# A change to a kernel

A Trainium2 kernel in Tile. Each change is traced through the code before it is run; then its result is given, and at the end why.

## The inputs

From the reference program:

~~~python
D_MODEL = 1024
BATCH = 1
SEQ = 256
DEPTH = 2
HEAD_DIM = 64
A_HEADS = 8
A_KV_HEADS = 2
A_GROUP = A_HEADS // A_KV_HEADS
A_WINDOW = 128
A_BLOCK = 128
A_BAND_BLOCKS = 3
B_HEADS = 8
GRID_W = 64
B_MAX_ROWS = 8
B_WIN_C = 16
B_QBLOCK_C = 16
B_KBAND_C = 32
FFN_HIDDEN = -(-8 * D_MODEL // (3 * 256)) * 256
ROPE_THETA = 10000.0
EPS = 1e-6
NEG = -1e30
A_Q_W = A_HEADS * HEAD_DIM
A_KV_W = A_KV_HEADS * HEAD_DIM
B_W = B_HEADS * HEAD_DIM
IN_WIDTHS = [A_Q_W, A_KV_W, A_KV_W, B_W, B_W, B_W, D_MODEL, D_MODEL]
IN_COLS = sum(IN_WIDTHS)
IN_SPLITS = np.cumsum(IN_WIDTHS)[:-1].tolist()
N_HEADS_A = 8
HEAD_DIM_A = 64
D_A = N_HEADS_A * HEAD_DIM_A
ATTN_PATTERNS = ((128, 1), (512, 4), (2048, 16))
ATTN_BLOCK = 128
NUM_BUCKETS = 32
MAX_DISTANCE = 2048
N_HEADS_M = 4
HEAD_DIM_M = 128
D_M = N_HEADS_M * HEAD_DIM_M
CONV_K = 4
MLSTM_CHUNK = 128
P_IN = 3 * D_A + 2 * D_M
D_FF = 2816
N_EXPERTS = 8
TOP_K = 2
D_FF_E = 3584
N_DENSE = (DEPTH + 1) // 2
N_MOE = DEPTH // 2
def setup_inputs(seed=0):
    out = dict(first_inputs(seed))
    for name, value in second_inputs(seed + 1).items():
        if name != "x":
            out[name + "_2"] = value
    return out
def setup_inputs(seed=0):
    import zlib
    import numpy as np
    out = dict(_drawn_inputs(seed))
    spreads = {}
    factors = {'attn_norm_g': 7.415,
     'q_norm_a': 8.0,
     'k_norm_a': 8.0,
     'sink_a': 8.0,
     'q_norm_b': 8.0,
     'k_norm_b': 8.0,
     'rel_bias_b': 2.836,
     'rel_bias_2': 3.507,
     'b_gate_2': 8.0,
     'conv_b_2': 8.0,
     'm_norm_g_2': 25.453,
     'router_b_2': 8.0}
    for name, (base, spread) in spreads.items():
        noise = np.random.default_rng([zlib.crc32(name.encode()), seed]).standard_normal(out[name].shape)
        drawn = base * np.exp(spread * noise) if base else spread * noise
        out[name] = __import__('jax').numpy.asarray(drawn.astype(out[name].dtype))
    for name, factor in factors.items():
        out[name] = (out[name] * factor).astype(out[name].dtype)
    return out
~~~

## The kernel

This version passes the check below. Parts that the changes do not touch are left out, as marked.

~~~python
import contextlib
import math
import numpy as np
import concourse.bass as bass
import concourse.tile as tile
from concourse import mybir
F32 = mybir.dt.float32
F32R = mybir.dt.float32r
I32 = mybir.dt.int32
AF = mybir.ActivationFunctionType
ALU = mybir.AluOpType
AX = mybir.AxisListType
S, D, NL, FF, FE, NE = 256, 1024, 2, 2816, 3584, 8
NEG = -1e30
ALPHA = (2.0 * NL) ** 0.25
TWO_PI = 2.0 * math.pi
MAGIC = 12582912.0
_BUFS = {
    "raw": 4, "wh": 5, "wl": 5, "s2": 24, "bc": 2, "tiny": 40, "mm": 4, "ax": 4,
    "gqb": 2, "hg": 2, "ropeg": 4, "taps": 2, "wif": 2, "bif": 2, "stats": 2, "rms": 4,
}
_AHEAD = 3
_WAIT = {"h": 3, "y": 2, "a": 0, "q": 4, "k": 3, "b": 2, "s0": 1, "s1": 1, "s2": 2, "s3": 2, "o": 1, "mix": 3, "u": 3, "x": 2, "n0": 2, "n1": 1}
_WAIT.update({f"m{i}": 1 for i in range(15)})
_WAIT.update({"q": 5, "s3": 3, "n0": 3, "m0": 0, "m2": 2})
_PAIRS = 3
_BESIDE = 1
_POOL = 2
_EVERY = 10
_EXTRA = ["0", "1", "2", "s2"]
_GROUPS = 1
_COLS = {}
def _constants():
    p = np.arange(128)
    cols = {}
    cols["ident"] = np.eye(128)
    cols["inv"] = np.tile((10000.0 ** (-np.arange(32, dtype=np.float64) / 32))[None, :], (128, 1))
    key = np.arange(S)[None, :]
    far = np.where(np.abs(key[:, :128] + 128 - p[:, None]) <= 128, 0.0, NEG)
    cols["mask"] = np.concatenate([far.T, np.zeros((128, 128)), far], axis=1)
    low = p[None, :] <= p[:, None]
    cols["cmask"] = np.where(low, 0.0, NEG)
    cols["cmaskT"] = np.where(low.T, 0.0, NEG)
    cols["upper"] = (p[:, None] <= p[None, :]).astype(float)
    cols["supper"] = (p[:, None] < p[None, :]).astype(float)
    cols["ones"] = np.ones((128, 128))
    cols["iota"] = np.tile(p[None, :] + 1.0, (128, 1))
    cols["rev8"] = np.tile((8.0 - np.arange(8))[None, :], (128, 1))
    at = 0
    for k, v in cols.items():
        cols[k] = v.astype(np.float32)
        _COLS[k] = (at, at + v.shape[1])
        at += v.shape[1]
    return np.ascontiguousarray(np.concatenate(list(cols.values()), axis=1))
_CST = _constants()
def _multiplicity():
    p = np.arange(128)[:, None]
    dist = np.concatenate([p - np.arange(128)[None, :], p + 128 - np.arange(256)[None, :]], axis=1)
    c = (
        ((dist >= 0) & (dist <= 128)).astype(int)
        + ((dist >= 0) & (dist <= 512) & (dist % 4 == 0))
        + ((dist >= 0) & (dist <= 2048) & (dist % 16 == 0))
    )
    return np.where(c > 0, np.log(np.maximum(c, 1)), NEG).astype(np.float32)
class _Nothing:
    shape = (128, 1)
    def __getattr__(self, name):
        return self
    def __call__(self, *a, **k):
        return self
    def __getitem__(self, i):
        return self
    def __enter__(self):
        return self
    def __exit__(self, *a):
        return None
    def __gt__(self, o):
        return self
class Weights:
    def __init__(self):
        self.pieces, self.parts = [], []
        self.size = {}
    def add(self, blocks, w, e):
        name = "wpre" if e is None else "wexp"
        per, sub = 2048 // w, 1024 // w
        for i in range(0, len(blocks), per):
            part = blocks[i : i + per]
            n = len(part)
            key = (name, e)
            at = self.size.get(key, 0)
            self.size[key] = at + 128 * n * w
            for j in range(0, n, sub):
                self.parts.append((len(self.pieces), j, min(sub, n - j)))
            self.pieces.append((name, e, at, n, w, part))
class Stream:
    def __init__(self, k, order, e=None):
        self.k, self.order, self.e = k, order, e
        self.used = self.split = self.loaded = self.over = 0
        self.raw, self.ready = {}, {}
        self.to_pool = 0
        self.done = -1
        self.slots, last, used = [], {}, {}
        ring, many = ["raw"] * _BUFS["raw"], {"raw": _BUFS["raw"], "s2": _GROUPS}
        wide = e is None
        for i, piece in enumerate(order.pieces):
            if wide and piece[0] == "wexp":
                ring, wide = _EXTRA + ring, False
            if i == len(order.pieces) - 12:
                ring = [a for a in ring if a != "bc"]
            a = ring.pop(0)
            ring.append(a)
            used[a] = used.get(a, -1) + 1
            slot = a, used[a] % many.get(a, 1)
            self.slots.append((a, last.get(slot, -1)))
            last[slot] = i
    def room(self, a, n, w):
        k = self.k
        if a == "raw":
            return [k.tl(k.ring, "raw", [128, n, w])], n
        if a == "bc":
            return [k.row(1024).rearrange("p (n w) -> p n w", w=w) for _ in range(2)], 1024 // w
        if a == "s2":
            return [k.s2(1, 512) for _ in range(n)], 1
        at = 2048 * int(a)
        return [k.wide[:, at : at + n * w].rearrange("p (n w) -> p n w", w=w)], n
    def load(self, upto):
        k = self.k
        while self.loaded < len(self.order.pieces) and (self.loaded < upto or self.slots[self.loaded][1] <= self.done):
            name, e, at, n, w, _ = self.order.pieces[self.loaded]
            size = 128 * n * w
            a = self.slots[self.loaded][0]
            if name == "wpre":
                src = k.io[name][at : at + size].rearrange("(p n c) -> p n c", p=128, n=n)
            else:
                e = self.e if e < 0 else e
                src = k.io[name][bass.ds(e, 1), at : at + size].rearrange("o (p n c) -> (o p) n c", p=128, n=n)
            tiles, per = self.room(a, n, w)
            for i, raw in enumerate(tiles):
                k.nc.sync.dma_start(raw, src[:, per * i : per * i + per])
            self.raw[self.loaded] = tiles, per
            self.loaded += 1
    def ahead(self, upto):
        k = self.k
        nc = k.nc
        parts = self.order.parts
        while self.split < min(upto, len(parts)):
            p, j, m = parts[self.split]
            e = self.order.pieces[p][1]
            self.load(p + 1)
            (tiles, per), w = self.raw[p], self.order.pieces[p][4]
            wh = k.tl(k.ring, "wh", [128, m, w], F32R)
            wl = k.tl(k.ring, "wl", [128, m, w], F32R)
            engine = nc.gpsimd if self.to_pool > 0 or e is not None and self.split % _EVERY == 0 else nc.vector
            self.to_pool -= 1
            step = min(m, per)
            for i in range(0, m, step):
                h, l = wh[:, i : i + step], wl[:, i : i + step]
                raw = tiles[(j + i) // per][:, (j + i) % per : (j + i) % per + step]
                nc.scalar.copy(h, raw)
                engine.tensor_tensor(l, raw, h.bitcast(F32), op=ALU.subtract)
            self.ready[self.split] = [(wh[:, i], wl[:, i]) for i in range(m)]
            self.split += 1
            if self.split == len(parts) or parts[self.split][0] != p:
                del self.raw[p]
                self.done = p
                self.load(0)
    def next(self):
        self.used += 1
        self.ahead(max(self.used, min(self.used + _AHEAD, self.over + _BUFS["wh"])))
        return self.ready.pop(self.used - 1)
    def release(self):
        self.over += 1
        self.ahead(min(self.used + _AHEAD, self.over + _BUFS["wh"]))
class Transposed:
    def __init__(self, k, make):
        self.k, self.make = k, make
        self.tiles = None
        self.gens, self.r, self.rh = {}, [None, None], [None, None]
    def parts(self):
        if self.tiles is None:
            k = self.k
            self.tiles = [k.tl(k.keep, tag, [128, 8, S], F32R) for tag in ("xTh", "xTl")]
        return self.tiles
    def feed(self, t, n):
        self.gens[t, n] = None
        self.gens[t, n] = self.k.go(self.make(t, n, self))
    def cut(self, t, n, src):
        hi, lo = (a[:, 4 * n : 4 * n + 4, 128 * t : 128 * t + 128] for a in self.parts())
        self.k.split_T(lambda i: src[:, 128 * i : 128 * i + 128], 4, hi, lo)
    def all(self):
        self.k.finish(*self.gens.values())
    def __call__(self, t, k):
        self.k.finish(self.gens[t, k // 4])
        hi, lo = self.parts()
        return hi[:, k, 128 * t : 128 * t + 128], lo[:, k, 128 * t : 128 * t + 128]
class Kernel:
    def __init__(self, tc, io, upto="all", orders=None):
        self.tc, self.nc, self.io = tc, tc.nc, io
        self.upto = upto
        self.dry = orders is None
        self.orders = [Weights(), Weights()] if orders is None else orders
        self.order = self.orders[0]
        self.stream = None if self.dry else Stream(self, self.order)
        self.uid = 0
        self.ev = 0
        self.side = []
    def tl(self, pool, tag, shape, dt=F32):
        self.uid += 1
        if self.dry:
            return _Nothing()
        return pool.tile(list(shape), dt, tag=tag, name=f"{tag}_{self.uid}", bufs=_BUFS.get(tag, 1))
    def s2(self, *shape, dt=F32):
        return self.tl(self.work, "s2", [128, *shape], dt)
    def row(self, *shape):
        return self.tl(self.work, "bc", [128, *shape])
    def tiny(self, *shape):
        return self.tl(self.small, "tiny", [128, *shape])
    def ax(self, *shape):
        return self.tl(self.psum, "ax", [128, *shape])
    def mm(self, *shape):
        return self.tl(self.psum, "mm", [128, *shape])
    def c(self, name):
        a, b = _COLS[name]
        return self.cst[:, a:b]
    def bcast_row(self, dst, src, queue=None):
        (queue or self.nc.gpsimd).dma_start(dst, src.partition_broadcast(128))
    def go(self, gen):
        self.side.append(gen)
        self.step(gen)
        return gen
    def step(self, gen):
        try:
            next(gen)
        except StopIteration:
            self.side.remove(gen)
    def tick(self):
        for g in list(self.side):
            if g in self.side:
                self.step(g)
    def wait(self, name):
        for _ in range(_WAIT[name]):
            yield
    def until(self, *gens):
        while any(g in self.side for g in gens):
            yield
    def finish(self, *gens):
        for g in gens:
            while g in self.side:
                self.tick()
    def begin(self, blocks, w=512, e=None):
        if self.dry:
            self.order.add(blocks, w, e)
    def parts(self, n, w=512):
        sub = 1024 // w
        for j in range(0, n, sub):
            m = min(sub, n - j)
            yield j, ([(_Nothing(), _Nothing())] * m if self.dry else self.stream.next())
    def used(self):
        if not self.dry:
            self.stream.release()
    def mac(self, out, x, w, first, last):
        nc = self.nc
        (xh, xl), (wh, wl) = x, w
        nc.tensor.matmul(out, xh, wh, start=first, stop=False)
        nc.tensor.matmul(out, xh, wl, start=False, stop=False)
        nc.tensor.matmul(out, xl, wh, start=False, stop=last)
    def project(self, lhs, nk, cols, done, k0=0, w=512, outer=0):
        self.begin([(128 * (k0 + k), cols) for k in range(nk)], w)
        sub = 1024 // w
        out = [None, None]
        def part(t, j, blocks):
            if out[t] is None:
                out[t] = self.mm(w)
            for i, b in enumerate(blocks):
                k = j + i
                self.mac(out[t], lhs(t, k), b, k == 0, k == nk - 1)
            if j + len(blocks) == nk:
                done(t, out[t])
            self.tick()
        it = list(range(0, nk, sub))
        inner = len(it) - outer
        gen = self.parts(nk, w)
        for _ in range(inner):
            j, blocks = next(gen)
            for t in range(2):
                part(t, j, blocks)
            self.used()
        rest = list(gen)
        for t in range(2):
            for j, blocks in rest:
                part(t, j, blocks)
                if t:
                    self.used()
    def project_T(self, xT, arr, l, c0, done):
        nc = self.nc
        self.begin([(128 * k, [(arr, (l,), c0, 512)]) for k in range(8)])
# ... lines 297 to 299 left out
        for j, blocks in self.parts(8):
# ... lines 301 to 313 left out
            self.used()
    def evac(self, dst, src):
        nc = self.nc
        self.ev += 1
        if self.ev % 2:
            nc.scalar.copy(dst, src)
        else:
            nc.vector.tensor_copy(dst, src)
    def rstd(self, ss, shape, scale, eps):
        nc = self.nc
        r = self.tiny(*shape)
        nc.gpsimd.tensor_scalar(r, ss, scale, eps, op0=ALU.mult, op1=ALU.add)
        mh = self.mhalf
        nc.gpsimd.tensor_tensor(r, r, mh.to_broadcast([128, *shape]), op=ALU.pow)
        return r
    def split_T(self, src, n, hi, lo, scale=None):
        nc = self.nc
        ps = self.ax(n, 128)
        for i in range(n):
            nc.tensor.transpose(ps[:, i], src(i), self.c("ident"))
        if scale is None:
            nc.scalar.copy(hi, ps)
            nc.vector.tensor_tensor(lo, ps, hi.bitcast(F32), op=ALU.subtract)
        else:
            nc.scalar.activation(hi, ps, AF.Copy, scale=scale)
            nc.vector.scalar_tensor_tensor(lo, ps, scale, hi.bitcast(F32), op0=ALU.mult, op1=ALU.subtract)
    def to_T(self, src, n, dst):
        nc = self.nc
        ps = self.ax(n, 128)
        for i in range(n):
            nc.tensor.transpose(ps[:, i], src(i), self.c("ident"))
        self.evac(dst, ps)
    def plain(self, t, n, xT):
        z = slice(512 * n, 512 * n + 512)
        yield
        xT.cut(t, n, self.x[t][:, z])
# ... lines 350 to 369 left out
    def normed(self, g, b, also=None):
        st = [self.tiny(2, 6) for _ in range(2)]
        def f(t, n, xT):
            nc = self.nc
            V = nc.vector
            x = self.x[t]
            V.bn_stats(st[t][:, n], x[:, 512 * n : 512 * n + 512])
            if n == 0:
                yield from self.until_set(xT.gens, (t, 1))
                yield from self.until(xT.gens[t, 1])
                return
            mv = self.tiny(2)
            V.bn_aggr(mv, st[t])
            r = self.rstd(mv[:, 1:2], (1,), 1.0, 1e-5)
            if t == 0 and not self.dry:
                self.stream.to_pool = _POOL
            Z = [slice(512 * i, 512 * i + 512) for i in range(2)]
            for z in Z:
                V.scalar_tensor_tensor(x[:, z], x[:, z], mv[:, 0:1], g[:, z], op0=ALU.subtract, op1=ALU.mult)
            for z in Z:
                V.scalar_tensor_tensor(x[:, z], x[:, z], r, b[:, z], op0=ALU.mult, op1=ALU.add)
            for i in range(2):
                yield from self.wait("n1" if i else "n0")
                xT.cut(t, i, x[:, Z[i]])
            if also is not None:
                also(t)
        return f
    def until_set(self, d, key):
        while key not in d:
            yield
    def rope_tables(self):
        nc = self.nc
        pos = self.tiny(2)
        V = nc.gpsimd
        V.tensor_copy(pos, self.pos)
        ang, n, nh, nl, t0 = [self.s2(2, 32) for _ in range(5)]
        def less(a, v):
            V.tensor_scalar(t0, a, v, None, op0=ALU.mult)
            V.tensor_tensor(ang, ang, t0, op=ALU.subtract)
# ... lines 409 to 415 left out
        rest, parts = TWO_PI, []
# ... lines 417 to 442 left out
    def rope_gains(self, g, scale):
        V = self.nc.vector
        gc = self.tl(self.small, "ropeg", [128, 2, 64])
        gs = self.tl(self.small, "ropeg", [128, 2, 64])
        for half in range(2):
            a = slice(32 * half, 32 * half + 32)
            b = slice(32 - 32 * half, 64 - 32 * half)
            ga = g[:, None, a].to_broadcast([128, 2, 32])
            gb = g[:, None, b].to_broadcast([128, 2, 32])
            V.scalar_tensor_tensor(gc[:, :, a], self.cos, scale, ga, op0=ALU.mult, op1=ALU.mult)
            V.scalar_tensor_tensor(gs[:, :, a], self.sin if half else self.nsin, scale, gb, op0=ALU.mult, op1=ALU.mult)
        return gc, gs
# ... lines 455 to 468 left out
    def rope(self, qn, nh, gains, t, out):
        V = self.nc.vector
        gc, gs = gains
        sw = self.s2(nh, 64)
        V.tensor_tensor(
            sw.rearrange("p h (two d) -> p h two d", two=2),
            qn.rearrange("p h (two d) -> p h two d", two=2)[:, :, ::-1, :],
            gs[:, t].rearrange("p (two d) -> p two d", two=2)[:, None].to_broadcast([128, nh, 2, 32]),
            op=ALU.mult,
        )
        V.tensor_tensor(qn, qn, gc[:, t, None].to_broadcast([128, nh, 64]), op=ALU.mult)
        V.tensor_tensor(out, qn, sw, op=ALU.add)
    def softmax_pair(self, t, h0, q, k, v, bias, nk, sink, o):
        nc = self.nc
        V = nc.vector
        nt = nk // 128
        ps = self.ax(2, nk)
        P = self.s2(2, nk)
        for i in range(2):
            for kt in range(nt):
                nc.tensor.matmul(ps[:, i, 128 * kt : 128 * kt + 128], q(t, h0 + 2 * i), k(h0 + 2 * i, kt), start=True, stop=True)
        yield from self.wait("s0")
        mx, nm, den = self.tiny(2), self.tiny(2), self.tiny(2)
        for i in range(2):
# ... lines 493 to 498 left out
        V.tensor_scalar(nm, mx, -1.0, None, op0=ALU.mult)
        yield from self.wait("s1")
        for i in range(2):
            nc.scalar.activation(P[:, i], P[:, i], AF.Exp, bias=nm[:, i : i + 1], accum_out=den[:, i : i + 1])
# ... lines 503 to 510 left out
        PT = P.rearrange("p a (b c) -> p (a b) c", c=128)
        for i in range(2 * nt):
            nc.tensor.transpose(pt[:, i], PT[:, i], self.c("ident"))
        self.evac(PT, pt)
        yield from self.wait("s3")
        po = ps[:, 0, 0:128].rearrange("p (a b) -> p a b", a=2)
        for i in range(2):
# ... lines 518 to 524 left out
        live = []
# ... lines 526 to 546 left out
    def heads_out(self, o, y, t):
        y[t] = None
        yield from self.wait("o")
        hi, lo = self.s2(4, 128, dt=F32R), self.s2(4, 128, dt=F32R)
        f = o.rearrange("p h d -> p (h d)")
        self.split_T(lambda i: f[:, 128 * i : 128 * i + 128], 4, hi, lo)
        y[t] = hi, lo
    def ffn(self, xT, gate_up, down, first, nxt):
        nc = self.nc
        (ga, gi, g0), (ua, ui, u0) = gate_up
        da, di = down
        x = self.x
        done = 0
        nj = FF // 256
        for seg in (6, 5):
            uT = {}
            def hidden(j, t, ps):
                u = self.s2(2, 256)
                if xT.r[t] is None:
                    nc.scalar.activation(u[:, 0], ps[:, 0:256], AF.Silu)
                    nc.vector.tensor_tensor(u[:, 1], ps[:, 256:512], u[:, 0], op=ALU.mult)
                else:
                    nc.scalar.activation(u[:, 0], ps[:, 0:256], AF.Silu, scale=xT.r[t])
                    nc.vector.scalar_tensor_tensor(u[:, 1], ps[:, 256:512], xT.r[t], u[:, 0], op0=ALU.mult, op1=ALU.mult)
                yield from self.wait("u")
                d = self.s2(4, 128, dt=F32R)
                self.split_T(lambda i: u[:, 1, 128 * i : 128 * i + 128], 2, d[:, 0:2], d[:, 2:4])
                uT[j, t] = d
            gens = {}
            def start(j):
                return lambda t, ps: gens.__setitem__((j, t), self.go(hidden(j, t, ps)))
            for j in range(done, done + seg):
                cols = [(ga, gi, g0 + 256 * j, 256), (ua, ui, u0 + 256 * j, 256)]
                self.project(xT, 8, cols, start(j), outer=4 if j == 0 else 0)
            def lhs(t, k):
                j = done + k // 2
                self.finish(gens[j, t])
                d = uT[j, t]
                return d[:, k % 2], d[:, 2 + k % 2]
            last = done + seg == nj
            for n in range(2):
                def add(t, ps):
                    xs = x[t][:, 512 * n : 512 * n + 512]
                    if done == 0 and first != 1.0:
                        nc.vector.scalar_tensor_tensor(xs, xs, first, ps, op0=ALU.mult, op1=ALU.add)
                    else:
                        nc.vector.tensor_tensor(xs, xs, ps, op=ALU.add)
                    if last:
                        nxt.feed(t, n)
                self.project(lhs, 2 * seg, [(da, di, 512 * n, 512)], add, k0=2 * done, outer=4 if last and n else 0)
            done += seg
    def branches(self, G, which, l):
        V = self.nc.vector
        for br, (wait, y, arr, side) in enumerate(which):
            def lhs(t, k):
                self.finish(wait)
                return y[t][0][:, k], y[t][1][:, k]
            for n in range(2):
                def gated(t, ps):
                    z = D * side + 512 * n
                    g = G[t][:, z : z + 512]
                    V.scalar_tensor_tensor(g, g, 1.0, ps, op0=ALU.add, op1=ALU.mult)
                    if br:
                        V.tensor_tensor(G[t][:, 512 * n : 512 * n + 512], G[t][:, 512 * n : 512 * n + 512], G[t][:, D + 512 * n : D + 512 * n + 512], op=ALU.add)
                        self.mixed[t, n] = self.go(self.mix(G, t, n))
                self.project(lhs, 4, [(arr, (l,), 512 * n, 512)], gated, outer=2 if br else 0)
    def mix(self, G, t, n):
        yield from self.wait("mix")
        hi, lo = self.s2(4, 128, dt=F32R), self.s2(4, 128, dt=F32R)
        self.split_T(lambda i: G[t][:, 512 * n + 128 * i : 512 * n + 128 * i + 128], 4, hi, lo, scale=0.5)
        self.mixed_T[t, n] = hi, lo
    def mixed_lhs(self, t, k):
        self.finish(self.mixed[t, k // 4])
        hi, lo = self.mixed_T[t, k // 4]
        return hi[:, k % 4], lo[:, k % 4]
    def heads_g(self, l):
        hg = self.tl(self.small, "hg", [128, 264])
        self.bcast_row(hg, self.io["heads_g"][l])
        return hg
    def first_block(self, l, xT, nxt, heads):
        nc = self.nc
        V = nc.vector
# ... lines 629 to 637 left out
        G = [self.tl(self.keep, f"gate{t}", [128, 2 * D]) for t in range(2)]
        W = lambda c0, n: [("w_in", (l,), c0, n)]
# ... lines 640 to 657 left out
        def prep_k(t, ps):
            V.tensor_scalar(va[:, t], ps[:, 128:256], xT.r[t], None, op0=ALU.mult)
            kn = yield from self.head_norm(ps[:, 0:128], 2, xT.r[t])
            yield
            kd = self.s2(2, 2, 64)
            self.rope(kn, 2, gains["k"], t, kd[:, :, 0])
            V.tensor_copy(kd[:, :, 1], kd[:, :, 0])
            yield from self.wait("k")
            f = kd.rearrange("p h two d -> p h (two d)")
            self.to_T(lambda i: f[:, i], 2, kT[:, :, 128 * t : 128 * t + 128])
        later = lambda f: lambda t, ps: prep.append(self.go(f(t, ps)))
        def keep_v(t, ps):
            vb[t] = self.s2(512)
            V.tensor_scalar(vb[t], ps, xT.r[t], None, op0=ALU.mult)
        vb = {}
        self.project(xT, 8, W(1792, 512), keep_v, outer=4)
        self.project(xT, 8, W(0, 512), later(prep_q))
        self.project(xT, 8, W(512, 256), later(prep_k), w=256)
        ya, yb = {}, {}
        pa = list(prep)
        A = self.go(self.attention(
# ... lines 679 to 685 left out
        def prep_b(dst, gain):
            def f(t, ps):
                qn = yield from self.head_norm(ps, 8, xT.r[t])
                V.tensor_tensor(qn, qn, gain[:, None].to_broadcast([128, 8, 64]), op=ALU.mult)
                yield from self.wait("b")
                d = self.s2(4, 128)
                r = qn.rearrange("p h d -> p (h d)")
                self.to_T(lambda i: r[:, 128 * i : 128 * i + 128], 4, d)
                dst[t] = d
            return f
        self.project(xT, 8, W(768, 512), later(prep_b(qT2, gqb)))
        self.project(xT, 8, W(1280, 512), later(prep_b(kT2, gkb)))
        B = self.go(self.attention(
# ... lines 699 to 705 left out
            def tanh(t, ps):
                nc.scalar.activation(G[t][:, 512 * j : 512 * j + 512], ps, AF.Tanh, scale=xT.rh[t])
# ... lines 708 to 712 left out
        xT = Transposed(self, self.scaled(g))
        for n in range(2):
            def add(t, ps):
                xs = x[t][:, 512 * n : 512 * n + 512]
                V.tensor_tensor(xs, xs, ps, op=ALU.add)
                xT.feed(t, n)
            self.project(self.mixed_lhs, 8, [("w_out", (l,), 512 * n, 512)], add, outer=4 if n else 0)
        self.ffn(xT, (("w_gate", (l,), 0), ("w_up", (l,), 0)), ("w_down", (l,)), 1.0, nxt)
    def log_sigmoid(self, f, shape):
        nc = self.nc
        V = nc.vector
# ... lines 724 to 743 left out
    def conv(self, ps, taps, h, xx, wait):
        nc = self.nc
        V = nc.vector
# ... lines 747 to 756 left out
    def mlstm(self, l, deps, xx, thz, mg, bif, wif, out):
        nc = self.nc
        V, T = nc.vector, nc.tensor
# ... lines 760 to 805 left out
        ps = self.ax(4, 128)
# ... lines 807 to 809 left out
        nc.scalar.activation(kt, ps, AF.Copy, scale=0.5 * sc)
        lf = yield from self.log_sigmoid(gf, (2, 4))
        ps = self.ax(3, 4)
# ... lines 813 to 820 left out
        C = None
        for t in range(2):
            z = slice(128 * t, 128 * t + 128)
            mx = self.tiny(4)
            A, W = self.s2(4, 128), self.s2(4, 128)
# ... lines 826 to 862 left out
            if t == 0:
                V.tensor_tensor(kt, kt, A[:, :, 127:128].to_broadcast([128, 4, 128]), op=ALU.mult)
                yield from self.wait("m11")
                C = vv[:, 3]
# ... lines 867 to 900 left out
            out[t] = hi, lo
    def ln_rows(self, l, i):
        g, b = self.row(D), self.row(D)
        self.bcast_row(g, self.io["ln_g"][l, i])
        self.bcast_row(b, self.io["ln_b"][l, i])
        return g, b
    def second_block(self, l, xT):
        nc, io = self.nc, self.io
        V = nc.vector
# ... lines 910 to 925 left out
        G = [self.tl(self.keep, f"gate{t}", [128, 2 * D]) for t in range(2)]
        xx, thz, convs = {}, {}, []
        def conv(c, ps):
            for i in range(2):
                convs.append(self.go(self.conv(ps[:, i], taps[:, c + i], c + i, xx, None)))
        def tanh_z(t, ps):
            thz[t] = self.s2(512)
            nc.scalar.activation(thz[t], ps, AF.Tanh, scale=0.5)
# ... lines 934 to 936 left out
        M = self.go(self.mlstm(l, convs, xx, thz, mg, bif, wif, ym))
        qT, kT, va = {}, {}, {}
        def keep(dst, scale):
            def f(c, ps):
                d = self.s2(2, S)
                nc.scalar.activation(d, ps, AF.Copy, scale=scale)
                dst[c // 2] = d
            return f
        def keep_v(t, ps):
            va[t] = self.s2(512)
            self.evac(va[t], ps)
        self.project_T(xT, "w_in_2", l, 0, keep(qT, 0.125))
        self.project_T(xT, "w_in_2", l, 512, keep(kT, 1.0))
        self.project(xT, 8, [("w_in_2", (l,), 1024, 512)], keep_v)
        half = lambda h: slice(64 * (h % 2), 64 * (h % 2) + 64)
        pair = lambda h: (h // 4, h // 2 % 2)
        A = self.go(self.attention(
# ... lines 954 to 963 left out
                def gate(t, ps):
                    g = G[t][:, D * n + 512 * j : D * n + 512 * j + 512]
                    V.tensor_tensor(g, ps, bg[:, 512 * j : 512 * j + 512], op=ALU.add)
                    nc.scalar.activation(g, g, AF.Tanh, scale=0.5)
                self.project(xT, 8, [("w_gate_2", (l,), D * n + 512 * j, 512)], gate)
        if l % 2:
            self.load_router()
        self.mixed, self.mixed_T = {}, {}
        self.branches(G, ((M, ym, "w_br_m_2", 1), (A, ya, "w_br_a_2", 0)), l)
        g, b = self.ln_rows(l, 0)
        xT = Transposed(self, self.normed(g, b, None if l % 2 == 0 else self.split_x))
        for n in range(2):
            def add(t, ps):
                xs = x[t][:, 512 * n : 512 * n + 512]
                V.scalar_tensor_tensor(xs, xs, ALPHA, ps, op0=ALU.mult, op1=ALU.add)
                xT.feed(t, n)
            self.project(self.mixed_lhs, 8, [("w_o_2", (l,), 512 * n, 512)], add, outer=4 if n else 0)
        g, b = self.ln_rows(l, 1)
        if l % 2 == 0:
            nxt = Transposed(self, self.normed(g, b))
            self.ffn(xT, (("ffn_w13_2", (l // 2,), 0), ("ffn_w13_2", (l // 2,), FF)), ("ffn_w2_2", (l // 2,)), ALPHA, nxt)
            return nxt
        if self.upto == "pre":
            xT.all()
            for t in range(2):
                nc.sync.dma_start(io["out"][128 * t : 128 * t + 128], x[t])
            return
        self.moe(xT)
        self.last_norm(g, b)
    def last_norm(self, g, b):
        nc = self.nc
        V = nc.vector
        st, mv, r, m = [], [], [], []
        for t in range(2):
            st.append(self.tiny(2, 6))
            mv.append(self.tiny(2))
            for n in range(2):
                V.bn_stats(st[t][:, n], self.x[t][:, 512 * n : 512 * n + 512])
            V.bn_aggr(mv[t], st[t])
            r.append(self.rstd(mv[t][:, 1:2], (1,), 1.0, 1e-5))
        for t in range(2):
            for n in range(2):
                z = slice(512 * n, 512 * n + 512)
                x = self.x[t][:, z]
                V.scalar_tensor_tensor(x, x, mv[t][:, 0:1], g[:, z], op0=ALU.subtract, op1=ALU.mult)
                V.scalar_tensor_tensor(x, x, r[t], b[:, z], op0=ALU.mult, op1=ALU.add)
            nc.sync.dma_start(self.io["out"][128 * t : 128 * t + 128], self.x[t])
    def load_router(self):
        nc, io = self.nc, self.io
        V = nc.vector
        rw = self.s2(8, 8)
        nc.gpsimd.dma_start(rw, io["router_w"])
        rs = self.tl(self.small, "r_w", [128, 8, 16], F32R)
        nc.scalar.copy(rs[:, :, 0:8], rw)
        V.tensor_tensor(rs[:, :, 8:16], rw, rs[:, :, 0:8].bitcast(F32), op=ALU.subtract)
        rb = self.tl(self.small, "r_b", [128, 8])
        self.bcast_row(rb, io["router_b"])
        self.router = rs, rb
    def split_x(self, t):
        nc = self.nc
        if t == 0:
            self.xh = self.tl(self.keep, "gate0", [128, 2, D], F32R)
            self.xl = self.tl(self.keep, "gate1", [128, 2, D], F32R)
        nc.scalar.copy(self.xh[:, t], self.x[t])
        nc.vector.tensor_tensor(self.xl[:, t], self.x[t], self.xh[:, t].bitcast(F32), op=ALU.subtract)
    def route(self, xT):
        nc, io = self.nc, self.io
        V, T = nc.vector, nc.tensor
        x = self.x
        rs, rb = self.router
        L = self.tiny(2, 8)
        for t in range(2):
            ps = self.ax(16)
            for k in range(8):
                xh, xl = xT(t, k)
                T.matmul(ps, xh, rs[:, k], start=k == 0, stop=False)
                T.matmul(ps, xl, rs[:, k], start=False, stop=k == 7)
            V.tensor_tensor(L[:, t], ps[:, 0:8], rb, op=ALU.add)
            V.tensor_tensor(L[:, t], L[:, t], ps[:, 8:16], op=ALU.add)
        bc = [128, 2, 8]
        rev = self.c("rev8")[:, None].to_broadcast(bc)
        def top(L):
            v, at, oh = self.tiny(2), self.tiny(2), self.tiny(2, 8)
            V.reduce_max(v, L, axis=AX.X)
            V.tensor_tensor(oh, L, v[:, :, None].to_broadcast(bc), op=ALU.is_equal)
            V.tensor_tensor(oh, oh, rev, op=ALU.mult)
            V.reduce_max(at, oh, axis=AX.X)
            V.tensor_tensor(oh, oh, at[:, :, None].to_broadcast(bc), op=ALU.is_equal)
            return v, oh
        v1, o1 = top(L)
        V.scalar_tensor_tensor(L, o1, -3e38, L, op0=ALU.mult, op1=ALU.add)
        v2, o2 = top(L)
        e, w = self.tiny(2), self.tiny(2)
        V.tensor_tensor(e, v2, v1, op=ALU.subtract)
        nc.scalar.activation(e, e, AF.Exp)
        V.tensor_scalar(w, e, 1.0, None, op0=ALU.add)
        V.reciprocal(w, w)
        V.tensor_tensor(e, e, w, op=ALU.mult)
        keep = lambda n: self.tl(self.small, n, [128, 2, 8])
        gate, sel, key = keep("r_gate"), keep("r_sel"), keep("r_key")
        V.tensor_tensor(sel, o1, o2, op=ALU.add)
        V.tensor_tensor(o1, o1, w[:, :, None].to_broadcast(bc), op=ALU.mult)
        V.tensor_tensor(o2, o2, e[:, :, None].to_broadcast(bc), op=ALU.mult)
        V.tensor_tensor(gate, o1, o2, op=ALU.add)
        ps = self.ax(3, 8)
        T.matmul(ps[:, 0], self.c("supper"), sel[:, 0], start=True, stop=True)
        T.matmul(ps[:, 1], self.c("ones"), sel[:, 0], start=True, stop=False)
        T.matmul(ps[:, 1], self.c("supper"), sel[:, 1], start=False, stop=True)
        V.scalar_tensor_tensor(key, ps[:, 0:2], 1.0, sel, op0=ALU.add, op1=ALU.mult)
        self.gate, self.key = gate, key
        ps = self.ax(8)
        T.matmul(ps, self.c("ones"), sel[:, 0], start=True, stop=False)
        T.matmul(ps, self.c("ones"), sel[:, 1], start=False, stop=True)
        most = self.tiny(1)
        V.reduce_max(most, ps, axis=AX.X)
        self.most = self.tl(self.small, "r_most", [128, 1], I32)
        V.tensor_copy(self.most, most)
        for t in range(2):
            V.tensor_scalar(x[t], x[t], ALPHA, None, op0=ALU.mult)
    def gather(self, key, side, got):
        nc = self.nc
        V, T = nc.vector, nc.tensor
        oh = self.s2(4, 128, dt=F32R)
        for t in range(2):
            V.tensor_scalar(oh[:, t], self.c("iota"), key[:, t], None, op0=ALU.is_equal)
        yield
        ps = self.ax(2, 128)
        for t in range(2):
            T.transpose(ps[:, t], oh[:, t].bitcast(F32), self.c("ident"))
        nc.scalar.copy(oh[:, 2:4], ps)
        both = self.tl(self.keep, ("xTh", "xTl")[side], [128, 2, 8, 128], F32R)
        for c0 in range(0, 8, 4):
            for i, src in enumerate((self.xh, self.xl)):
                yield
                ps = self.ax(4, 128)
                for c in range(4):
                    for t in range(2):
                        z = slice(128 * (c0 + c), 128 * (c0 + c) + 128)
                        T.matmul(ps[:, c], src[:, t, z], oh[:, t], start=t == 0, stop=t == 1)
                self.evac(both[:, i, c0 : c0 + 4], ps)
        parts = [both[:, 0], both[:, 1]]
        got += [oh, *parts]
    def expert(self, e, got, gate, between):
        nc = self.nc
        V, T = nc.vector, nc.tensor
        gen, parts = got
        self.finish(gen)
        oh, xh, xl = (_Nothing(),) * 3 if self.dry else parts
        hT, gens = {}, {}
        def hidden(j, ps):
            u = self.s2(2, 256)
            nc.scalar.activation(u[:, 0], ps[:, 0:256], AF.Silu)
            V.tensor_tensor(u[:, 1], ps[:, 256:512], u[:, 0], op=ALU.mult)
            yield from self.wait("h")
            d = self.s2(4, 128, dt=F32R)
            self.split_T(lambda i: u[:, 1, 128 * i : 128 * i + 128], 2, d[:, 0:2], d[:, 2:4])
            hT[j] = d
        def scatter(n, ps):
            yh, yl = self.s2(512, dt=F32R), self.s2(512, dt=F32R)
            nc.scalar.copy(yh, ps)
            V.tensor_tensor(yl, ps, yh.bitcast(F32), op=ALU.subtract)
            yield from self.wait("y")
            for t in range(2):
                ps = self.ax(512)
                T.matmul(ps, oh[:, 2 + t], yh, start=True, stop=False)
                T.matmul(ps, oh[:, 2 + t], yl, start=False, stop=True)
                xs = self.x[t][:, 512 * n : 512 * n + 512]
                V.scalar_tensor_tensor(xs, ps, gate[:, t], xs, op0=ALU.mult, op1=ALU.add)
                yield
        nj = FE // 256
        nxt = None
        for j in range(nj):
            if j == nj - 3:
                nxt = between()
            self.begin([(128 * k, [("exp_w13_2", (0,), 256 * j, 256), ("exp_w13_2", (0,), FE + 256 * j, 256)]) for k in range(8)], e=e)
            ps = self.mm(512)
            for k0, blocks in self.parts(8):
                for i, b in enumerate(blocks):
                    k = k0 + i
                    self.mac(ps, (xh[:, k], xl[:, k]), b, k == 0, k == 7)
                if k == 7:
                    gens[j] = self.go(hidden(j, ps))
                self.tick()
                self.used()
        nk = FE // 128
        for n in range(2):
            self.begin([(128 * k, [("exp_w2_2", (0,), 512 * n, 512)]) for k in range(nk)], e=e)
            ps = self.mm(512)
            for k0, blocks in self.parts(nk):
                for i, b in enumerate(blocks):
                    k = k0 + i
                    self.finish(gens[k // 2])
                    d = hT[k // 2]
                    self.mac(ps, (d[:, k % 2], d[:, 2 + k % 2]), b, k == 0, k == nk - 1)
                if k == nk - 1:
                    last = self.go(scatter(n, ps))
                self.tick()
                self.used()
        return nxt, last
    def moe(self, xT):
        nc, tc = self.nc, self.tc
        V = nc.vector
        self.route(xT)
        col = lambda a, e: a[:, :, e : e + 1]
        def gather(e):
            got = []
            return self.go(self.gather(col(self.key, e), e % 2, got)), got
        got = gather(0)
        for e in range(NE):
            got, last = self.expert(e, got, col(self.gate, e), lambda: gather(e + 1) if e + 1 < NE else None)
        self.finish(last)
        n = nc.values_load(self.most[0:1, 0:1], min_val=0, max_val=S)
        with tc.If(n > 128):
            V.tensor_scalar(self.key, self.key, -128.0, None, op0=ALU.add)
            with tc.For_i(0, NE) as e, self.again(e):
                got = []
                gen = self.go(self.gather(col(self.key, 0), 0, got))
                _, last = self.expert(-1, (gen, got), col(self.gate, 0), lambda: None)
                self.finish(last)
                for a in (self.key, self.gate):
                    spare = self.tiny(2, 8)
                    V.tensor_copy(spare, a)
                    V.tensor_copy(a[:, :, 0:7], spare[:, :, 1:8])
    @contextlib.contextmanager
    def again(self, e):
        before = self.order, self.stream
        self.order = self.orders[1]
        self.stream = None if self.dry else Stream(self, self.order, e)
        yield
        self.order, self.stream = before
    def run(self):
        nc, tc, io = self.nc, self.tc, self.io
        with tc.tile_pool(name="keep", bufs=1) as self.keep, tc.tile_pool(name="ring", bufs=1) as self.ring, \
             tc.tile_pool(name="work", bufs=1) as self.work, tc.tile_pool(name="small", bufs=1) as self.small, \
             tc.tile_pool(name="psum", bufs=4, space=bass.MemoryType.PSUM) as self.psum, tc.manual_schedule():
            self.pos = self.tl(self.small, "posi", [128, 2], I32)
            nc.gpsimd.dma_start(self.pos, io["pos"])
            heads = self.heads_g(0)
            self.x = [self.tl(self.keep, f"x{t}", [128, D]) for t in range(2)]
# ... lines 1203 to 1208 left out
            nc.sync.dma_start(self.x[1], io["x"][128:256])
            if not self.dry:
                self.stream.load(2)
            nc.sync.dma_start(self.cst[:, 160:], io["cst"][:, 160:])
            if not self.dry:
                self.stream.load(_BUFS["raw"])
            self.mhalf = self.tl(self.small, "mhalf", [128, 1])
            nc.gpsimd.memset(self.mhalf, -0.5)
            xT = Transposed(self, self.scaled(g))
            for n in range(2):
                for t in range(2):
                    xT.feed(t, n)
            xT.all()
            self.tables = self.go(self.rope_tables())
            for l in range(NL):
# ... lines 1224 to 1233 left out
                if self.upto == f"a{l}":
                    xT.all()
                    for t in range(2):
                        nc.sync.dma_start(io["out"][128 * t : 128 * t + 128], self.x[t])
# ... lines 1238 to 1241 left out
def _bias_b(rb):
# ... lines 1243 to 1251 left out
    at = np.where(valid, dr * rb.shape[3] + np.clip(dc, 0, 30), n)
    flat = np.concatenate([rb.reshape(2, 8, n), np.full((2, 8, 1), NEG, np.float32)], axis=2)
    got = flat[:, :, at]
    return np.ascontiguousarray(got.transpose(0, 2, 1, 3, 4)).reshape(2, 128, 8 * 6 * 64)
def _bias_d(rb):
    p = np.arange(128)[:, None]
    dist = np.concatenate([p - np.arange(128)[None, :], p + 128 - np.arange(256)[None, :]], axis=1)
    d = np.maximum(dist, 0)
    far = np.log(np.maximum(d, 16).astype(np.float32) / np.float32(16)) / np.float32(math.log(128)) * np.float32(16)
    bucket = np.where(d < 16, d, np.minimum(16 + far.astype(np.int32), 31))
    return rb[bucket].transpose(0, 2, 1)
# ... lines 1263 to 1284 left out
_PRE = ("w_in", "w_proj_a", "w_proj_b", "w_out", "w_gate", "w_up", "w_down",
        "w_in_2", "w_gate_2", "w_br_a_2", "w_br_m_2", "w_o_2", "ffn_w13_2", "ffn_w2_2")
def _pack(out, order, inp, name, e):
    for n, at_e, at, nb, w, part in order.pieces:
        if (n, at_e) != (name, e):
            continue
        rows = []
        for k0, cols in part:
            rows.append(np.concatenate([inp[r[0]][r[1]][k0 : k0 + 128, r[2] : r[2] + r[3]] for r in cols], axis=1))
        block = np.concatenate(rows, axis=1)
        out[at : at + block.size] = block.reshape(-1)
def build(inp, upto="all"):
    import concourse.bacc as bacc
    nc = bacc.Bacc("TRN2", target_bir_lowering=False, num_devices=1)
    arrays = _small(inp)
    io = {k: nc.dram_tensor(f"in_{k}", v.shape, mybir.dt.from_np(v.dtype), kind="ExternalInput").ap() for k, v in arrays.items()}
    sizes = {"wpre": (sum(int(np.prod(inp[k].shape)) for k in _PRE),), "wexp": (NE, 3 * D * FE)}
    for k, shape in sizes.items():
        io[k] = nc.dram_tensor(f"in_{k}", shape, F32, kind="ExternalInput").ap()
    io["out"] = nc.dram_tensor("out_0_dram", (S, D), F32, kind="ExternalOutput").ap()
    dry = Kernel(_Nothing(), {k: _Nothing() for k in io}, upto)
    dry.run()
    with tile.TileContext(nc) as tc:
        Kernel(tc, io, upto, dry.orders).run()
    arrays["wpre"] = np.zeros(sizes["wpre"], np.float32)
    arrays["wexp"] = np.zeros(sizes["wexp"], np.float32)
    _pack(arrays["wpre"], dry.orders[0], inp, "wpre", None)
    for e in range(NE):
        _pack(arrays["wexp"][e], dry.orders[0], {n: inp[n][:, e] for n in ("exp_w13_2", "exp_w2_2")}, "wexp", 0)
    return nc, {f"in_{k}": v for k, v in arrays.items()}
def kernel(**inputs):
    from concourse.bass_utils import run_bass_kernel_spmd
    nc, arrays = build({k: np.asarray(v) for k, v in inputs.items()})
    r = run_bass_kernel_spmd(nc, [arrays], core_ids=[0])
    return r.results[0]["out_0_dram"].reshape(1, S, D)
~~~

## The check

Each version is built for the chip and then run in the instruction-level simulator with its race detector on. The run must end, and the outputs must be finite and agree with the reference within bounds. A version can fail by a data race, a semaphore race, a deadlock, NaN or inf, wrong values, a read of memory that it has not written, or a refusal by the build. The simulator fills memory that was never written with NaN and refuses most reads of bytes that still belong to an earlier tile. Tile gives a tile its slot at its first write; tiles of one tag take their slots in the order in which the code first writes them, while other ready work may be reordered; a deadlock over slots is found when the kernel is built.

## Change 1, to the kernel above

~~~diff
--- before.py
+++ after.py
@@ -20,14 +20,15 @@
     "gqb": 2, "hg": 2, "ropeg": 4, "taps": 2, "wif": 2, "bif": 2, "stats": 2, "rms": 4,
 }
 _AHEAD = 3
-_WAIT = {"h": 3, "y": 2, "a": 0, "q": 4, "k": 3, "b": 2, "s0": 1, "s1": 1, "s2": 2, "s3": 2, "o": 1, "mix": 3, "u": 3, "x": 2, "n0": 2, "n1": 1}
+_WAIT = {"g": 2, "h": 3, "y": 2, "a": 0, "q": 4, "k": 3, "b": 2, "s0": 1, "s1": 1, "s2": 2, "s3": 2, "o": 1, "mix": 3, "u": 3, "x": 2, "n0": 2, "n1": 1}
 _WAIT.update({f"m{i}": 1 for i in range(15)})
 _WAIT.update({"q": 5, "s3": 3, "n0": 3, "m0": 0, "m2": 2})
 _PAIRS = 3
 _BESIDE = 1
 _POOL = 2
 _EVERY = 10
-_EXTRA = ["0", "1", "2", "s2"]
+_EXTRA = ["0", "1", "2", "s2", "bc"]
+_LEAD = 4
 _GROUPS = 1
 _COLS = {}
 def _constants():
@@ -98,7 +99,7 @@
         self.used = self.split = self.loaded = self.over = 0
         self.raw, self.ready = {}, {}
         self.to_pool = 0
-        self.done = -1
+        self.done, self.held, self.lead = -1, True, _AHEAD
         self.slots, last, used = [], {}, {}
         ring, many = ["raw"] * _BUFS["raw"], {"raw": _BUFS["raw"], "s2": _GROUPS}
         wide = e is None
@@ -126,6 +127,8 @@
     def load(self, upto):
         k = self.k
         while self.loaded < len(self.order.pieces) and (self.loaded < upto or self.slots[self.loaded][1] <= self.done):
+            if self.held and self.slots[self.loaded][0] == "bc":
+                return
             name, e, at, n, w, _ = self.order.pieces[self.loaded]
             size = 128 * n * w
             a = self.slots[self.loaded][0]
@@ -166,11 +169,11 @@
                 self.load(0)
     def next(self):
         self.used += 1
-        self.ahead(max(self.used, min(self.used + _AHEAD, self.over + _BUFS["wh"])))
+        self.ahead(max(self.used, min(self.used + self.lead, self.over + _BUFS["wh"])))
         return self.ready.pop(self.used - 1)
     def release(self):
         self.over += 1
-        self.ahead(min(self.used + _AHEAD, self.over + _BUFS["wh"]))
+        self.ahead(min(self.used + self.lead, self.over + _BUFS["wh"]))
 class Transposed:
     def __init__(self, k, make):
         self.k, self.make = k, make
@@ -978,8 +981,8 @@
                 V.scalar_tensor_tensor(xs, xs, ALPHA, ps, op0=ALU.mult, op1=ALU.add)
                 xT.feed(t, n)
             self.project(self.mixed_lhs, 8, [("w_o_2", (l,), 512 * n, 512)], add, outer=4 if n else 0)
-        g, b = self.ln_rows(l, 1)
         if l % 2 == 0:
+            g, b = self.ln_rows(l, 1)
             nxt = Transposed(self, self.normed(g, b))
             self.ffn(xT, (("ffn_w13_2", (l // 2,), 0), ("ffn_w13_2", (l // 2,), FF)), ("ffn_w2_2", (l // 2,)), ALPHA, nxt)
             return nxt
@@ -988,8 +991,7 @@
             for t in range(2):
                 nc.sync.dma_start(io["out"][128 * t : 128 * t + 128], x[t])
             return
-        self.moe(xT)
-        self.last_norm(g, b)
+        self.last_norm(*self.moe(xT, l))
     def last_norm(self, g, b):
         nc = self.nc
         V = nc.vector
@@ -1087,22 +1089,28 @@
         for t in range(2):
             V.tensor_scalar(oh[:, t], self.c("iota"), key[:, t], None, op0=ALU.is_equal)
         yield
+        rows = []
+        for n in range(2):
+            ps = self.ax(512)
+            z = slice(512 * n, 512 * n + 512)
+            i = 0
+            for t in range(2):
+                for src in (self.xh, self.xl):
+                    T.matmul(ps, oh[:, t], src[:, t, z], start=i == 0, stop=i == 3)
+                    i += 1
+            rows.append(self.s2(512))
+            self.evac(rows[n], ps)
+            yield
         ps = self.ax(2, 128)
         for t in range(2):
             T.transpose(ps[:, t], oh[:, t].bitcast(F32), self.c("ident"))
         nc.scalar.copy(oh[:, 2:4], ps)
         both = self.tl(self.keep, ("xTh", "xTl")[side], [128, 2, 8, 128], F32R)
-        for c0 in range(0, 8, 4):
-            for i, src in enumerate((self.xh, self.xl)):
-                yield
-                ps = self.ax(4, 128)
-                for c in range(4):
-                    for t in range(2):
-                        z = slice(128 * (c0 + c), 128 * (c0 + c) + 128)
-                        T.matmul(ps[:, c], src[:, t, z], oh[:, t], start=t == 0, stop=t == 1)
-                self.evac(both[:, i, c0 : c0 + 4], ps)
-        parts = [both[:, 0], both[:, 1]]
-        got += [oh, *parts]
+        for n in range(2):
+            yield from self.wait("g")
+            z = slice(4 * n, 4 * n + 4)
+            self.split_T(lambda i: rows[n][:, 128 * i : 128 * i + 128], 4, both[:, 0, z], both[:, 1, z])
+        got += [oh, both[:, 0], both[:, 1]]
     def expert(self, e, got, gate, between):
         nc = self.nc
         V, T = nc.vector, nc.tensor
@@ -1160,9 +1168,15 @@
                 self.tick()
                 self.used()
         return nxt, last
-    def moe(self, xT):
+    def moe(self, xT, l):
         nc, tc = self.nc, self.tc
         V = nc.vector
+        xT.all()
+        if not self.dry:
+            self.stream.held, self.stream.lead = False, _BUFS["wh"]
+            self.stream.load(0)
+            self.stream.ahead(self.stream.used + self.stream.lead)
+            self.stream.lead = _LEAD
         self.route(xT)
         col = lambda a, e: a[:, :, e : e + 1]
         def gather(e):
@@ -1171,6 +1185,7 @@
         got = gather(0)
         for e in range(NE):
             got, last = self.expert(e, got, col(self.gate, e), lambda: gather(e + 1) if e + 1 < NE else None)
+        rows = self.ln_rows(l, 1)
         self.finish(last)
         n = nc.values_load(self.most[0:1, 0:1], min_val=0, max_val=S)
         with tc.If(n > 128):
@@ -1184,6 +1199,7 @@
                     spare = self.tiny(2, 8)
                     V.tensor_copy(spare, a)
                     V.tensor_copy(a[:, :, 0:7], spare[:, :, 1:8])
+        return rows
     @contextlib.contextmanager
     def again(self, e):
         before = self.order, self.stream
~~~

### Trace

1. Hunks in diff order.
 - `_WAIT` gains `"g"`: two yields. `_EXTRA` gains `"bc"` and `_LEAD = 4` is new: these touch the load ring and tag `bc` (2 buffers).
 - `Stream.__init__` gains `held`, `lead`. `load` returns at a `bc` piece while held.
 - `next`/`release` use `self.lead`: they govern the depth in tags `wh`, `wl` (5 each).
 - `second_block`: `ln_rows(l, 1)` moves into the even branch; the odd branch uses `last_norm(*self.moe(xT, l))`.
 - `gather`: first gathers rows (`ax(512)`, two `s2(512)`), then calls `split_T` into `both`.
 - `moe`: adds `xT.all()`, unholds, fills ahead, and calls `ln_rows(l, 1)` after the experts, returning the rows.

2. The ring. At the first `wexp` piece, ring = 0, 1, 2, s2, bc, raw×4, so expert pieces E0..E3 take 0, 1, 2, s2 as before, and E4 takes bc. `many.get("bc", 1)` makes it one slot, and E13 names E4 as its `last`. At `len - 12` bc is filtered out, so the last 12 pieces never use it. For `again`, e is given, `wide` starts False, and the ring is raw only; its default `held` = True never matches anything.

3. Can the early return leave `self.raw[p]` missing? While held, `ahead` reaches at most `used + 3` parts. A piece of 4 blocks has 2 parts, so with all pre parts used the split reaches parts 0..2 of the expert order, that is E0 and E1. E4 is not needed until part 8. In `moe`, `held` becomes False before `ahead(used + 5)`, whose last part lies in E2. No KeyError follows.

4. Shapes of a bc piece. `room`: two `row(1024)` tiles viewed as [128, 2, 512], `per` = 1024 // 512 = 2. `load` sends `src[:, 0:2]` and `src[:, 2:4]`. In `ahead`, m = 2 and step = 2: for j = 0 `tiles[0][:, 0:2]`, for j = 2 `tiles[1][:, 0:2]`. Every byte read is loaded. The expert lists of 8 and 28 blocks divide by 4, so no piece is short. The subtraction may run on GpSimd, with SBUF operands only.

5. Who holds the two bc buffers when E4 is loaded? `ln_rows(l, 0)` gave g and b, read by `normed`. `xT.all()` runs every generator to its end before `self.stream.load(0)`, so those reads are written earlier in the program. Would any later row be live across it? `ln_rows(l, 1)` is no longer called beforehand in the odd block; the router bias sits in `r_b`. Later, E13 is loaded only when `done >= E4`, after both halves of E4 were split. The slot waits therefore point backwards.

6. The moved rows. `rows = self.ln_rows(l, 1)` comes after the loop over 8 experts; each `next()` forces its part to be split, so all bc pieces have been read by then. The two DMAs on the gpsimd queue wait for earlier readers only. The rows stay live over `tc.If` and `For_i`, where nothing allocates bc, and `last_norm` reads them. On the "pre" path no row is needed. The dry run returns `_Nothing` pairs, which unpack as a tuple of two.

7. wh/wl depth. On entry to `moe`, the last `project` with outer = 4 called `self.used()` for each of its rest parts at t = 1, so used = over. `ahead(used + 5)` fills 5 buffers, none with an unwritten reader. First trip: `next` gives used = U+1, over = U, limit min(U+5, U+5): nothing new. `release`: over = U+1, min(U+5, U+6) = U+5: nothing new. Second `next`: limit U+6 with over + 5 = U+6, which uses exactly the released buffer. The same holds in a middle trip; at the end `len(parts)` caps it. Five live at most.

8. s2 pressure, 24 buffers. The passing code keeps `d_0` while over 24 later s2 tiles are written, so slots come from a free pool and only the live count matters. Gather(e+1) starts at j = 11 and allocates oh. Tick 1: rows[0]. Tick 2: rows[1]. Tick 3: transposes, first g yield. Tick 5: split n = 0. Tick 7: split n = 1 and end, in the third part of j = 12. Upper bound at j = 12 part 2: d_0..d_11 = 12, u_11 = 1, load group 4, two oh, two rows: 21.

9. The other s2 peak is the down projection: 14 d, group 4, two oh, yh and yl: 22. Are rows still live there? No; they ended in j = 12. The group is replaced only after its own piece is done (`slots[...][1] <= self.done`), so it stays at 4. For gather(0) no d exists. Inside `For_i` there is no group at all. The 24 buffers suffice.

10. Values of the new gather. `T.matmul(ps, oh[:, t], src[:, t, z])`: stationary [token, slot], moving [token, 512], out[slot, c] = sum over tokens of oh·x. Four matmuls: i = 0 has start, i = 3 has stop, one group in one bank of 512 fp32. The Trainium skill's PSUM page says the first matmul clears the bank's bits and the following ones accumulate; here the columns are identical in all four and no other group shares the bank. The sum xh + xl restores x to fp32 rounding. Empty slots give zero.

11. Then `rows[n][:, 128i:128i+128]` is [slot, dim]; its transpose is [dim, slot], placed at `both[:, 0, 4n + i]`, which the expert reads as `xh[:, k]`, k = 4n + i. `split_T` writes hi as an F32R copy and lo as ps minus hi: the same split used for weights and hidden values. The scale is right: `x * ALPHA` happens in `route`, on x and not on xh/xl. The lambda reading `rows[n]` is used at once, so late binding does no harm.

12. Legality. Both matmul operands are F32R tiles; the row transposes are fp32 with the fp32 identity, as in the other `split_T` calls. PSUM is read by ScalarE and VectorE only. Each `ax` tile is evacuated in the step that fills it, so at most one of the gather's is live across its yields: none.

13. `both` reuse. Gather(0) takes tag xTh after `route` has read all of xT. Gather(e+1) takes the tag of side (e+1)%2, last read by expert e-1's up projections, which are written earlier. `got` is extended only at the end, and `expert` unpacks after `self.finish(gen)`.

14. `xh`/`xl` are written by `split_x` inside `normed`; `xT.all()` finishes that before any gather. In the overflow loop, `key` is shifted and `gather` reads the same tiles. The removed block carried only its own yields, and nothing counts ticks to know when `both` is ready.

15. Weighing. `run` and `project_T` are partly hidden, including where `wide` is allocated, but E0..E3 are loaded as before. The riskiest new access is the DMA of E4 into bc over the layer-norm rows; `held` with `xT.all()` before `load(0)` closes it. The next risk, s2 exhaustion, closes at 22 of 24. No fault has been found, so the forecast is a pass.

Verdict before the run: it passes the check (chance of passing: 87 in 100).

### Result

The version passed the check.

## Why change 1 passed

A near version deadlocked:

~~~text
DeadlockException: Deadlock detected!
Tile s2_2488_12442 (needed by I-12444, InstTensorTensor from kernel.py::1124) is waiting for a slot of tag 's2' of pool 'work' (bufs=24); all of that tag's slots are held by s2_2228_11365, s2_2271_11556, s2_2285_11610, s2_2298_11663, s2_2310_11717, s2_2330_11789, s2_2344_11843, s2_2358_11897, s2_2370_11949, s2_2386_12014, s2_2397_12053, s2_2406_12084, s2_2424_12178, s2_2437_12231, s2_2449_12285, s2_2453_12297, s2_2454_12298, s2_2455_12299, s2_2456_12300, s2_2461_12329, s2_2462_12330, s2_2463_12331, s2_2464_12332, s2_2487_12441.
[cut]
~~~

From that version to this one (the hunks that bear on the fault; 6 others are left out):

~~~diff
--- before.py
+++ after.py
@@ -28,6 +28,7 @@
 _POOL = 2
 _EVERY = 10
-_EXTRA = ["0", "1", "2", "s2", "s2"]
-_GROUPS = 2
+_EXTRA = ["0", "1", "2", "s2", "bc"]
+_LEAD = 4
+_GROUPS = 1
 _COLS = {}
 def _constants():
@@ -99,5 +100,5 @@
         self.raw, self.ready = {}, {}
         self.to_pool = 0
-        self.done = -1
+        self.done, self.held, self.lead = -1, True, _AHEAD
         self.slots, last, used = [], {}, {}
         ring, many = ["raw"] * _BUFS["raw"], {"raw": _BUFS["raw"], "s2": _GROUPS}
@@ -127,4 +128,6 @@
         k = self.k
         while self.loaded < len(self.order.pieces) and (self.loaded < upto or self.slots[self.loaded][1] <= self.done):
+            if self.held and self.slots[self.loaded][0] == "bc":
+                return
             name, e, at, n, w, _ = self.order.pieces[self.loaded]
             size = 128 * n * w
@@ -979,6 +982,6 @@
                 xT.feed(t, n)
             self.project(self.mixed_lhs, 8, [("w_o_2", (l,), 512 * n, 512)], add, outer=4 if n else 0)
-        g, b = self.ln_rows(l, 1)
         if l % 2 == 0:
+            g, b = self.ln_rows(l, 1)
             nxt = Transposed(self, self.normed(g, b))
             self.ffn(xT, (("ffn_w13_2", (l // 2,), 0), ("ffn_w13_2", (l // 2,), FF)), ("ffn_w2_2", (l // 2,)), ALPHA, nxt)
@@ -1161,7 +1169,13 @@
                 self.used()
         return nxt, last
-    def moe(self, xT):
+    def moe(self, xT, l):
         nc, tc = self.nc, self.tc
         V = nc.vector
+        xT.all()
+        if not self.dry:
+            self.stream.held, self.stream.lead = False, _BUFS["wh"]
+            self.stream.load(0)
+            self.stream.ahead(self.stream.used + self.stream.lead)
+            self.stream.lead = _LEAD
         self.route(xT)
         col = lambda a, e: a[:, :, e : e + 1]
@@ -1172,4 +1186,5 @@
         for e in range(NE):
             got, last = self.expert(e, got, col(self.gate, e), lambda: gather(e + 1) if e + 1 < NE else None)
+        rows = self.ln_rows(l, 1)
         self.finish(last)
         n = nc.values_load(self.most[0:1, 0:1], min_val=0, max_val=S)
~~~

The tightest place is the 24 slots of tag `s2` while an expert's down projection ends. `scatter` then needs `yh` and `yl` while the hidden tiles `hT`, the one-hot `oh` and the prefetched weights are live.

The near version had `_EXTRA = ["0", "1", "2", "s2", "s2"]` and `_GROUPS = 2`, so two pieces of four tiles sat in `s2`. Its message shows them: s2_2453 to s2_2456 and s2_2461 to s2_2464, eight of the 24 holders. s2_2487 and the waiting s2_2488 are likely `yh` and `yl`; the other 15 are likely hidden tiles and one-hots, whose split the message does not name. The request is the 25th.

This version keeps `_GROUPS = 1` and lists `s2` once. Four holders go, so that request would be the 21st; the upper count from the code is 14 + 4 + 2 + 2 = 22. The fifth extra piece moves to `bc`. That is free because `held` stops `bc` loads until `xT.all()` has finished the norm's readers, and `ln_rows(l, 1)` now comes after the experts. The rule, from the message and the code: the tiles of one tag that have to be live at the same time must not exceed its `bufs`.

On a chip. No chip run of this version is shown, and a pass in the simulator leaves that open.

The trace in hindsight. The forecast was right. Step 9 decided the `s2` budget at 22 of 24, and the near run confirms that budget is the sharp edge: four more tiles deadlock. Steps 5 and 6 closed the `bc` side, and step 8's 21 during the gather, 12 + 1 + 4 + 2 + 2, is an upper bound. The result settles the doubt over `s2` space and over `bc` slot order for this build. Whether the simulated input took the overflow branch is not shown. Step 15 names the left-out allocation of `wide`; the first four extra pieces do not depend on the change.

To carry over. When prefetched weights borrow slots from a work tag, count every live tile of that tag at the consumer's tightest allocation, here the first `yh` and `yl`. When they borrow another tag, check that its old readers are already issued and its next users come after the last borrowed piece is split.
